# A change to a kernel

A Trainium2 kernel in raw Bass. Each change is traced through the code before it is run; then its result is given, and at the end why.

## The inputs

From the reference program:

~~~python
D_MODEL = 1024
BATCH = 1
SEQ = 512
DEPTH = 2
MLA_HEADS = 4
QK_NOPE_DIM = 128
QK_ROPE_DIM = 64
QK_HEAD_DIM = QK_NOPE_DIM + QK_ROPE_DIM
V_HEAD_DIM = 128
Q_LORA_RANK = 256
KV_LORA_RANK = 128
ROPE_THETA = 10000.0
SB_HEADS = 4
SB_HEAD_DIM = 128
D_FF = 2816
CONV_WIDTH = 3
BLOCK_Q = 128
SUB = 16
N_SUB = BLOCK_Q // SUB
EPS = 1e-6
N_MOD = 6
MLA_WIDTH = MLA_HEADS * V_HEAD_DIM
SB_WIDTH = SB_HEADS * SB_HEAD_DIM
IN_SPLITS = (Q_LORA_RANK, KV_LORA_RANK, QK_ROPE_DIM, SB_WIDTH, SB_WIDTH, SB_WIDTH, D_MODEL, D_MODEL)
D_IN = sum(IN_SPLITS)
IN_SPLIT_POINTS = [sum(IN_SPLITS[:i + 1]) for i in range(len(IN_SPLITS) - 1)]
CTX_LEN = 256
GRID_W = 64
N_MIXERS = 2
N_HEADS = 16
N_KV_HEADS = 4
HEAD_DIM = D_MODEL // N_HEADS
KV_GROUP = N_HEADS // N_KV_HEADS
ROPE_PAIRS_PER_AXIS = HEAD_DIM // 4
Q_BLOCK = 128
CONV_WIDTH_2 = 31
CONV_PAD = CONV_WIDTH_2 // 2
D_FF_2 = (((8 * D_MODEL + 2) // 3 + 255) // 256) * 256
N_CONV_LAYERS = (DEPTH + N_MIXERS - 1) // N_MIXERS
def setup_inputs(seed=0):
    out = dict(first_inputs(seed))
    for name, value in second_inputs(seed + 1).items():
        if name != "x":
            out[name + "_2"] = value
    return out
def setup_inputs(seed=0):
    import zlib
    import numpy as np
    out = dict(_drawn_inputs(seed))
    spreads = {}
    factors = {'g_norm1': 8.0,
     'b_in': 6.863,
     'g_q_lat': 8.0,
     'g_kv_lat': 8.0,
     'g_q_head': 8.0,
     'g_k_head': 8.0,
     'g_norm2': 6.708,
     'b_conv': 6.88,
     'conv_b_pw1_2': 64.0,
     'conv_b_dw_2': 200.0,
     'conv_ln_g_2': 23.632,
     'conv_ln_b_2': 64.0,
     'conv_b_pw2_2': 64.0,
     'attn_q_g_2': 64.0,
     'attn_k_g_2': 64.0,
     'ctx_2': 4.085,
     'c_ctx_2': 4.177,
     'b_mod_2': 8.0,
     'norm_g_2': 6.834,
     'conv_w_pw1_2': 2.775,
     'conv_w_dw_2': 2.767,
     'attn_wq_2': 2.731,
     'attn_wk_2': 2.722}
    for name, (base, spread) in spreads.items():
        noise = np.random.default_rng([zlib.crc32(name.encode()), seed]).standard_normal(out[name].shape)
        drawn = base * np.exp(spread * noise) if base else spread * noise
        out[name] = __import__('jax').numpy.asarray(drawn.astype(out[name].dtype))
    for name, factor in factors.items():
        out[name] = (out[name] * factor).astype(out[name].dtype)
    return out
~~~

## The kernel

This version passes the check below. Parts that the changes do not touch are left out, as marked.

~~~python
import math
import numpy as np
import concourse.bass as bass
from concourse import mybir
ALU = mybir.AluOpType
ACT = mybir.ActivationFunctionType
AX = mybir.AxisListType
F32 = mybir.dt.float32
F32R = mybir.dt.float32r
I32 = mybir.dt.int32
P = 128
EPS = 1e-6
# ... lines 13 to 15 left out
class Tally:
# ... lines 17 to 25 left out
    def mark(self, name, *event, by=1):
        self.raised[name] = self.raised.get(name, 0) + by
        assert (name, event) not in self.at, (name, event)
        self.at[name, event] = self.raised[name]
        return self.sems[name], by
    def ready(self, name, *event):
        if self.known is None:
            return self.sems[name], self.at.get((name, event), 1)
        return self.sems[name], self.known[name, event]
# ... lines 35 to 59 left out
def write(nc, a, out, tally):
    mark, ready = tally.mark, tally.ready
    _, SEQ, D = a["x"].shape
    CTX = a["ctx_2"].shape[1]
    DEPTH = a["w_in"].shape[0]
    KD = D // P
# ... lines 66 to 76 left out
    CUTS = np.cumsum([0, 256, 128, 64, 512, 512, 512, D, D]).tolist()
    C_QL, C_KV, C_KR, C_Q, C_K, C_V, C_GM, C_GS, _ = CUTS
# ... lines 79 to 87 left out
    RAW, WS, TM = 3, 3, 3
    raw = [sb(f"raw{i}", [8 * P]) for i in range(RAW)]
# ... lines 90 to 108 left out
    MOD = {(b, l): sb(f"mod{b}_{l}", [6 * KD, b]) for b in (1, 2) for l in range(DEPTH)}
    DER = {(b, l): sb(f"der{b}_{l}", [4 * KD, b]) for b in (1, 2) for l in range(DEPTH)}
    vec_at, vec_rows = {}, []
    def vector(name, src, n, dup=False):
# ... lines 113 to 140 left out
    VEC = sum(r[1] for r in vec_rows)
# ... lines 142 to 146 left out
    def const(name, lo=0, n=None):
# ... lines 148 to 166 left out
    pos_i = at("pos_i", 24, [SEQ], I32)
# ... lines 168 to 195 left out
    JT = [nc.alloc_sbuf_tensor_at(f"both_tmp{i}", [P, SPAN], F32, offset=int(kc_base + 3136 * i)) for i in range(TM)]
    TMP = {**{("one", i): x for i, x in enumerate(TB)}, **{("both", i): x for i, x in enumerate(JT)}}
    SL = [nc.alloc_sbuf_tensor_at(f"both_gate{i}", [P, BOTH], F32, offset=int(tmp_base + 4 * BOTH * i)) for i in range(2)]
    U = [at(f"U{i}", 3.25 * i, [SPAN + 2 * PAD]) for i in range(2)]
    CV = at("CV", 6.5, [KD, SPAN])
    late = [at(f"late{i}", 31 + 3.125 * i, [SPAN]) for i in range(2)]
    prod = [at(f"prod{i}", 37.25 + 3.125 * i, [SPAN]) for i in range(3)]
    diag = at("diag", 46.75, [PE_TAPS, P])
    F_GROUPS = [(lo, min(lo + 4, FC)) for lo in range(0, FC, 4)]
    gb_h, gb_l = at("gb_h", 0, [4, BOTH], F32R), at("gb_l", 12, [4, BOTH], F32R)
    YB = at("YB", 24, [KD, BOTH])
    vt_c = [at(f"vt_c{i}", 16 + i, [CTX]) for i in range(2)]
    KT = (SEQ + CTX) // P
    V_BLOCKS = ((0, 1), (1, 0), (3, 4), (4, 3))
    q_parts = at("q_parts", 0, [2 * KD, SEQ], F32R)
    k_hi, k_lo = at("k_hi", 32, [KVH, SEQ + CTX], F32R), at("k_lo", 44, [KVH, SEQ + CTX], F32R)
    v_hi, v_lo = at("v_hi", 56, [KT, KVH + 2, HD], F32R), at("v_lo", 65, [KT, KVH + 2, HD], F32R)
    heads_in = [at(f"heads_in{i}", 74 + 2 * i, [SEQ]) for i in range(3)] + [spare]
    p2 = [nc.alloc_sbuf_tensor_at(f"p2{i}", [P, SEQ + CTX], F32, offset=int(hl_base + 8 * KB + 3 * KB * i)) for i in range(2)]
    p2 += [at(f"p2{i}", 74 + 3 * (i - 2), [SEQ + CTX]) for i in (2, 3)]
    p2.append(nc.alloc_sbuf_tensor_at("p24", [P, SEQ + CTX], F32, offset=int(tmp_base)))
    rs2 = [small[:, 32 + i:33 + i] for i in range(5)]
    ri2 = [small[:, 40 + i:41 + i] for i in range(5)]
    pt2_hi = [nc.alloc_sbuf_tensor_at(f"pt2_hi{i}", [P, KT, 2 * P], F32R, offset=int(hl_base - (16 - 6 * i) * KB)) for i in range(2)]
    pt2_lo = [nc.alloc_sbuf_tensor_at(f"pt2_lo{i}", [P, KT, 2 * P], F32R, offset=int(hl_base - (4 - 6 * i) * KB)) for i in range(2)]
    y2_h, y2_l = (q_parts[:, :, :].rearrange("p (j e) n -> p j e n", e=2)[:, :, e, :] for e in range(2))
    Y2 = at("Y2", 32, [KD, SEQ])
    x_out = [at(f"x_out{i}", 24 + 4 * i, [D]) for i in range(QT)]
    mx = [small[:, i:i + 1] for i in range(3)]
    nm = [small[:, 8 + i:9 + i] for i in range(3)]
    rs = [small[:, 16 + i:17 + i] for i in range(3)]
    ri = [small[:, 24 + i:25 + i] for i in range(3)]
    PS = nc.alloc_psum_tensor("PS", [P, 8, 512], F32)
    pieces = [], []
    for row, n, src, dup in vec_rows:
        while n:
            k = min(n, P - row % P)
            o = stage[row % P:row % P + k, row // P, :]
            to = pieces[row >= P]
            if dup:
                to.extend([(o[:, 0:64], src), (o[:, 64:128], src)])
            else:
                to.append((o, src[0:k, :]))
                src = src[k:, :]
            row, n = row + k, n - k
    for n in (["bank_full%d" % b for b in range(8)] + ["bank_free%d" % b for b in range(8)]
              + ["raw_in%d" % r for r in range(RAW)]
              + ["w0_in%d" % i for i in range(4)] + SIGNALS):
        tally.sems[n] = nc.alloc_semaphore(n)
    bank_of, use_of, uses = tally.banks, {}, {}
    holder, turn_of = {}, {"work": 0}
    slabs, split_no, release = [], {}, {}
    def full(job):
        return ready("bank_full%d" % bank_of[job], *job)
    def free(job):
        return tally.sems["bank_free%d" % bank_of[job]], use_of[job]
    def fill(job):
        return mark("bank_full%d" % bank_of[job], *job)
    def empty(job):
        return tally.sems["bank_free%d" % bank_of[job]], 1
    def bank(job, n=SEQ):
        if n > SEQ:
            return banks2(job, n)
        return PS[:, bank_of[job], 0:n]
    def banks2(job, n):
        b = bank_of[job]
        return PS[:, b:b + 2, :].rearrange("p b n -> p (b n)")[:, 0:n]
    MOD_BLOCKS = 6 * D // MOD_COLS
    mod_units, mod_events, mods_at = [], [], {}
    sums_over = {}
    attention_jobs = ([("k2", "x", g) for g in range(KVH)] + [("v2", "x", i) for i in range(2)]
                      + [("q2", "x", j) for j in range(KD)])
    CTX_HEADS = KVH + 2
    def stream(job):
        tag = job[1]
        if not isinstance(tag, tuple):
            return "x"
        return tag[1][-1] if tag[0] == "post" else "c" if tag[-1] == "c" else "x"
    def h_of(tag):
        if tag[-1] != "c":
            return Hh, Hl
        return HC[0 if tag[0:2] == ("n", 1) else 56]
    def head_in(job):
        return heads_in[attention_jobs.index(job) % len(heads_in)]
    def head_in_free(job):
        return full(("turned", *job)) if job[0] == "v2" else ready("low_parts", job)
    WARM = 8
    def by_pool(key):
        return key[0] in BLOCK_1_SLABS or key[0:2] == ("dn", 1)
    def low_ready(key):
        return ready("w_low_pool" if by_pool(key) else "w_low", key)
    block_cm = nc.Block()
    block = block_cm.__enter__()
    NS = {"x": SEQ, "c": CTX}
    @block.tensor
    def _(pe):
        def begin(job, ring="work"):
# ... lines 293 to 298 left out
            else:
                b, size = {"stat": 6, "mod": 7}[ring], 1
# ... lines 301 to 308 left out
        def slab(key, src, k, w, kind="split"):
            slabs.append((key, src if isinstance(src, list) else [(0, w, src)], k, w, kind))
            split_no[key] = len(split_no)
            pe.wait_ge(*low_ready(key))
            i = split_no[key] % WS
# ... lines 314 to 328 left out
        def linear(job, key, src, n):
            begin(job)
            w = slab(key, k_p(src), KD, src.shape[1])
            tally.h_reader[0] = job
            gemm(job, w, Hh, Hl, n).then_inc(*fill(job))
            release[key] = full(job)
            mods()
        def both(job, w, i, cols, x, c, first, last, streams="xc"):
            b, wh, wl = bank_of[job], w[0][:, i, cols], w[1][:, i, cols]
            for o, src, one in ((PS[:, b, :], x, "x"), (PS[:, b + 1, 0:CTX], c, "c")):
                if one in streams:
                    mm = three(o, wh, wl, src[0], src[1], first, last)
            return mm
        def linear_both(job, src, c_tag, kind="split"):
# ... lines 343 to 350 left out
        def linear_pair_both(tag, *two):
# ... lines 352 to 359 left out
            for s, t in (("x", tag), ("c", c_tag)):
                for i in range(KD):
                    pe.wait_ge(*ready("h_low", t, i))
                    for (job, _, _), w in zip(two, ws):
# ... lines 364 to 368 left out
        def linear_pair(tag, n, *two):
# ... lines 370 to 375 left out
            for i in range(KD):
                pe.wait_ge(*ready("h_low", tag, i))
                for (job, _, _), w in zip(two, ws):
# ... lines 379 to 385 left out
        def stat(job, parts, n, matrix="ones"):
            for ev, lo, hi, first, final in parts:
                if first:
                    begin(job, "stat" if stream(job) == "x" else "mod")
                pe.wait_ge(*ready("squares", ev))
                i = len(tally.squares) % 2
                tally.squares.append(ev)
                mm = pe.matmul(bank(job, n), const(matrix)[lo:hi, :], SQ[i][lo:hi, 0:n], start=first, stop=final,
                               skip_group_check=True)
                if final:
                    mm.then_inc(*fill(job))
                    tally.square_free[ev] = lambda: full(job)
                else:
                    mm.then_inc(*mark("squares_used", ev))
                    tally.square_free[ev] = lambda ev=ev: ready("squares_used", ev)
        def norm_stat(tag, c, n):
            stat(("ss", tag), [((tag, c), 0, P, c == 0, c == KD - 1)], n)
            if c == KD - 1 and stream(("ss", tag)) == "x":
                keep_warm()
# ... lines 405 to 408 left out
        def keep_warm(count=WARM):
            b = turn_of["work"]
            turn_of["work"] = (b + 1) % 6
            if holder.get(b):
                pe.wait_ge(*free(holder[b]))
            holder[b] = None
            for _ in range(count):
                pe.matmul(PS[:, b, :], const("ident"), cst[:, 0:512], start=True, stop=True)
# ... lines 417 to 441 left out
        def mods():
            pace[0] += 1
            if queue and pace[0] % pace[1] == 0:
                what, block_of, r = queue.pop(0)
                if what == "rows":
                    pe.wait_ge(*ready("mod_w_in", block_of, r))
                    mm = mod_rows(block_of, r, mod_w)
                    if r == KD - 1:
                        mm.then_inc(*fill(("mod", *block_of)))
                        mod_events.append(("row", block_of, len(slabs) + 3))
                    else:
                        mm.then_inc(*mark("mod_w_used", block_of, r))
                    mod_units.append((block_of, r, len(slabs)))
                elif what == "turn":
                    mod_turn(block_of)
                    mod_events.append(("column", block_of, len(slabs) + 3))
        def load_x(s):
            n = NS[s]
            for c in range(KD):
                job = ("x_t", s, c)
                begin(job)
                if c == 0:
                    pe.wait_ge(*ready("x_in", s))
                for t in range(n // P):
                    mm = pe.transpose(bank(job)[:, t * P:(t + 1) * P], xin[s][:, t, c * P:(c + 1) * P], const("ident"))
                mm.then_inc(*fill(job))
# ... lines 468 to 478 left out
        def ffn_both():
            tag, w2 = ("f", 0, "x"), a["ffn_w2_2"][0]
            for lo, hi in F_GROUPS:
                for f in range(lo, hi):
# ... lines 483 to 488 left out
                for j in range(KD):
                    key = ("dn_both", lo, j - j % 2, "w")
                    if j % 2 == 0:
                        w = slab(key, k_p(w2[lo * P:hi * P, j * P:(j + 2) * P]), hi - lo, 2 * P)
                    job = ("dn_both", lo, j)
                    begin(job, "pair")
                    for f in range(lo, hi):
# ... lines 496 to 498 left out
                        mm = both(job, w, f - lo, slice(j % 2 * P, (j % 2 + 1) * P), (g[0][0], g[1][0]), (g[0][1], g[1][1]),
                                  f == lo, f == hi - 1)
                    mm.then_inc(*fill(job))
                    release[key] = full(job)
                    if hi == FC and j > 0:
                        norm_stats(("post", ("ffn", 0, "x")), j - 1)
            norm_stats(("post", ("ffn", 0, "x")), KD - 1)
        def down(name, w_src, half, n, stat_tag):
            for j in range(KD):
                job = (*name, half, j)
                begin(job)
                for p, (lo, hi) in enumerate(PARTS):
                    key = (*job, p)
                    w = slab(key, k_p(w_src[(half * FH + lo) * P:(half * FH + hi) * P, j * P:(j + 1) * P]), hi - lo, P)
                    if j == 0:
                        pe.wait_ge(*ready("g_low", *name, half * FH + hi - 1))
                    mm = gemm(job, w, g_h[:, lo:hi, :], g_l[:, lo:hi, :], n, start=p == 0, stop=p == 1)
                    if p == 0:
                        mm.then_inc(*mark("w_used", key))
                        release[key] = ready("w_used", key)
                        mods()
                mm.then_inc(*fill(job))
                release[key] = full(job)
# ... lines 522 to 526 left out
        def conv_both():
# ... lines 528 to 536 left out
            for c in range(KD):
                for s, ring in (("x", "stat"), ("c", "mod")):
# ... lines 539 to 545 left out
            keep_warm(4)
            for s in ("x", "c"):
                pre(("ln", s), NS[s])
# ... lines 549 to 567 left out
        def pre(tag, n):
            for c in range(KD):
                norm_stat(tag, c, n)
        def attention_inputs():
# ... lines 572 to 575 left out
            stat(("ss", *jobs[0]), [(jobs[0], 0, P, True, True)], SEQ, "blocks")
            for i in range(2, len(jobs) + 2):
                if i < len(jobs):
                    name, _, g = job = jobs[i]
# ... lines 580 to 586 left out
                if one < len(jobs):
# ... lines 588 to 590 left out
                    else:
                        stat(("ss", *jobs[one]), [(jobs[one], 0, P, True, True)], SEQ, "blocks")
                if 0 <= i - CTX_HEADS < KVH:
                    ctx_key_stat(i - CTX_HEADS)
                if jobs[two][0] != "v2":
                    name, _, g = jobs[two]
# ... lines 597 to 601 left out
        def ctx_key_stat(g):
            stat(("ss", "k2", "c", g), [(("k2", "c", g), 0, P, True, True)], CTX, "blocks")
# ... lines 604 to 611 left out
        def latents(l):
            w_in, tag = a["w_in"][l], ("n1", l)
# ... lines 614 to 618 left out
            stat(("ss", "kv", l), [(("kv", l), 0, P, True, True)], SEQ)
            stat(("ss", "ql", l), [(("ql", l, j), 0, P, j == 0, j == QL - 1) for j in range(QL)], SEQ)
            for j in range(HEADS):
                linear(("q", l, j), ("q", l, j), w_in[:, C_Q + j * P:C_Q + (j + 1) * P], SEQ)
        def up_latents(l):
            key = ("ukv", l)
            w = slab(key, a["w_ukv"][l].rearrange("p (k c) -> p k c", k=1), 1, 2 * HEADS * P)
# ... lines 626 to 640 left out
            release[key] = full(job)
            W = NOPE + ROPE
            for pair in range(2):
                key = ("uq", l, pair)
                src = k_p(a["w_uq"][l][:, pair * 2 * W:(pair + 1) * 2 * W])
                w = slab(key, [(0, P, src[:, :, 0:P]), (P, 2 * P, src[:, :, W:W + P]),
# ... lines 647 to 657 left out
                release[key] = full(job)
        def keys_and_head_stats(l):
            w_in, tag = a["w_in"][l], ("n1", l)
            for i in range(2 * HEADS):
# ... lines 662 to 670 left out
                stat(("ss", side, l, h), [((side + "n", l, h), 0, P, True, False),
# ... lines 672 to 679 left out
        def stick_breaking(l):
# ... lines 681 to 717 left out
            mods_at["stick", l] = len(slabs)
# ... lines 719 to 722 left out
        def mla(l):
# ... lines 724 to 742 left out
            def pv(n, h, i):
                job = ("ym", l, h)
                if i == 0:
                    begin(job, "stat")
# ... lines 747 to 761 left out
        def merge(l):
            w_in, tag = a["w_in"][l], ("n1", l)
            for p in range(KD // 2):
# ... lines 765 to 767 left out
                for b, w_src, yh, yl in (("bm", "w_branch_mla", yml_h, yml_l), ("bs", "w_branch_sb", ysb_h, ysb_l)):
                    key = (b, l, p)
                    w = slab(key, k_p(a[w_src][l][:, 2 * p * P:(2 * p + 2) * P]), HEADS, 2 * P)
# ... lines 771 to 776 left out
                    release[key] = full(job)
                    mods()
        def ffn_1(l):
            tag = ("n2", l)
            for half in range(2):
# ... lines 782 to 788 left out
                down(("dn", 1, l, "x"), a["w_down"][l], half, SEQ,
                     ("n1", l + 1) if l + 1 < DEPTH else ("n", 0, "x"))
                if l == 1 and half == 0:
                    mods_at["load c"] = len(slabs)
                    load_x("c")
# ... lines 794 to 822 left out
                    mm.then_inc(*fill(rest))
            def pv(u):
                h, half = u // 2, u % 2
                job, g = ("y2", h), h * KVH // G_HEADS
                if half == 0:
                    begin(job, "mod")
                pe.wait_ge(*free(("pt2", h, 2 * half + 1)))
                pe.wait_ge(*free(("pt2_ctx", u)))
                b0 = V_BLOCKS[g][h % 2]
                o = bank(job)[:, half * 2 * P:(half + 1) * 2 * P]
                for kb in range(KT):
                    vh, vl = (v[:, kb, b0:b0 + 2, :].rearrange("p b d -> p (b d)") for v in (v_hi, v_lo))
                    ph, pl = pt2_hi[u % 2][:, kb, :], pt2_lo[u % 2][:, kb, :]
                    pe.matmul(o, vh, ph, start=kb == 0, stop=False, skip_group_check=True)
                    pe.matmul(o, vh, pl, start=False, stop=False, skip_group_check=True)
                    mm = pe.matmul(o, vl, ph, start=False, stop=kb == KT - 1, skip_group_check=True)
                mm.then_inc(*(fill(job) if half == 1 else mark("pt2_used", u)))
            for n in range(len(tiles) + 7):
                if n < len(tiles):
                    scores(n, *tiles[n])
                if n >= 8 and n % 2 == 0:
                    pv((n - 8) // 2)
                if 0 <= n - 4 < len(tiles):
                    turn(n - 4, *tiles[n - 4])
            for j in range(KD):
                job = ("wo2", j)
                begin(job)
                w = slab(job, k_p(a["attn_wo_2"][0, :, j * P:(j + 1) * P]), KD, P)
                if j == 0:
                    pe.wait_ge(*free(("y2", G_HEADS - 1)))
                gemm(job, w, y2_h, y2_l, SEQ).then_inc(*fill(job))
                release[job] = full(job)
                if j > 0:
                    norm_stat(("post", ("att", "x")), j - 1, SEQ)
            norm_stat(("post", ("att", "x")), KD - 1, SEQ)
        def vec_columns(tiles, event):
            pe.wait_ge(*ready(event))
            for v0 in range(tiles[0], tiles[-1] + 1, 4):
                job = ("vec", v0)
                begin(job)
                for v in range(v0, min(v0 + 4, tiles[-1] + 1)):
                    rows = min(P, VEC - v * P)
                    mm = pe.transpose(bank(job)[:, (v - v0) * P:(v - v0) * P + rows], stage[0:rows, v, :],
                                      const("ident")[0:rows, 0:rows])
                mm.then_inc(*fill(job))
# ... lines 868 to 876 stand in the diff
        mod_turn((1, 0, 0))
        pe.wait_ge(*ready("c_act", 2))
        start_mods(1, 0, 2)
        for l in range(DEPTH):
            latents(l)
            up_latents(l)
            keys_and_head_stats(l)
            stick_breaking(l)
            mla(l)
            merge(l)
            if l == 0:
                start_mods(1, 1, 3)
            for j in range(KD):
                job = ("wo", l, j)
                begin(job)
                w = slab(job, k_p(a["w_out"][l][:, j * P:(j + 1) * P]), KD, P)
                if j == 0:
                    pe.wait_ge(*ready("merged_low", l, KD - 1))
                gemm(job, w, mg_h, mg_l, SEQ).then_inc(*fill(job))
                release[job] = full(job)
                mods()
                if j > 0:
                    norm_stat(("n2", l), j - 1, SEQ)
            norm_stat(("n2", l), KD - 1, SEQ)
            ffn_1(l)
            if l == 0:
                start_mods(2, 0, 2)
                start_mods(2, 1, 2)
        assert not queue, queue
        pre(("n", 0, "c"), CTX)
        conv_both()
        for s in ("x", "c"):
            pre(("f", 0, s), NS[s])
        ffn_both()
        for s in ("x", "c"):
            pre(("n", 1, s), NS[s])
        attention_inputs()
        gqa_attend()
        pre(("f", 1, "x"), SEQ)
        ffn_2(1, "x")
        for t in range(QT):
            for half in range(2):
                job = ("out_t", t, half)
                begin(job)
                if t == 0 and half == 0:
                    pe.wait_ge(*ready("x_new", ("ffn", 1, "x"), KD - 1))
# ... lines 923 to 926 left out
    def first_slab(tag):
        return {"n1": ("kv", tag[1]), "n2": ("up", tag[1], 0, 0), "f": ("up1", *tag[1:], 0), "ln": ("pw2", tag[1], 0),
                "n": (("pw1a", "k2")[tag[1]] if tag[0] == "n" else "", tag[-1], 0)}[tag[0]]
    def slabs_ahead(key, done):
        while done[0] <= min(split_no[key] + 2, len(slabs) - 1):
            yield slabs[done[0]][0], done[0] % WS
            done[0] += 1
    def halves(slab, src, dst):
        _, _, k, w, kind = slab
        if kind != "twice":
            return src[:, 0:k * w], dst[:, 0:k * w]
        return (src[:, 0:k * w].rearrange("p (k c) -> p k c", k=k).unsqueeze(2).broadcast_to([P, k, 2, w]),
                dst[:, 0:2 * k * w].rearrange("p (k e c) -> p k e c", k=k, e=2))
    @block.vector
    def _(dve):
        keys = [s[0] for s in slabs]
        done = [0]
        slab_of = {s[0]: s for s in slabs}
        number = {s[0]: i for i, s in enumerate(slabs)}
        chain_n = [0]
        last = {"mod_t": None}
# ... lines 948 to 955 left out
        def ahead(key):
            for k, i in slabs_ahead(key, done):
                mod_work(done[0])
                if by_pool(k):
                    continue
                src, high = halves(slab_of[k], raw[number[k] % RAW], Wh[i])
                _, low = halves(slab_of[k], raw[number[k] % RAW], Wl[i])
                dve.wait_ge(*ready("w_high", k))
                dve.tensor_tensor(low, src, high.bitcast(F32), ALU.subtract).then_inc(*mark("w_low", k))
        def mod_work(slab_n):
            while mod_events and mod_events[0][2] <= slab_n:
                what, block_of, _ = mod_events.pop(0)
# ... lines 968 to 971 left out
        def mod_row_out(block_of):
            job = ("mod", *block_of)
            dve.wait_ge(*full(job))
            if last["mod_t"]:
                dve.wait_ge(*full(last["mod_t"]))
            last["mod_t"] = ("mod_t", *block_of)
# ... lines 978 to 1016 left out
        def norm_to_h(tag, n, g, sh, gains=None, ring="one"):
            s = stream(("ss", tag))
            high, lo = h_of(tag)
            rstd(("ss", tag), n, D)
# ... lines 1021 to 1039 left out
        def mod_out(b, l):
# ... lines 1041 to 1045 left out
            for v, (lo, hi) in parts.items():
                for i, part, g, plus in (((0, 1, ("g1", l), True), (1, 4, ("g2", l), True)) if b == 1 else
                                         ((0, 1, 0, True), (1, 4, 2, True), (2, 2, 1, False), (3, 5, 3, False))):
                    if lo <= part < hi:
# ... lines 1050 to 1056 left out
        def low_of(o, hi, i, n, name, *event):
            tmp_free[i] = after(dve.tensor_tensor(o, TMP[i][:, 0:n], hi.bitcast(F32), ALU.subtract), name, *event)
        def post_norm(tag, n, src, gg, ring="one"):
            s = tag[-1]
            rstd(("ss", ("post", tag)), n, D)
# ... lines 1062 to 1080 left out
        def conv_both():
# ... lines 1082 to 1132 left out
            for s in ("x", "c"):
                tag, n, slot = ("ln", s), NS[s], {}
                high, lo = h_of(tag)
                rstd(("ss", tag), n, D)
# ... lines 1137 to 1150 left out
        def ffn_both():
            norms_to_h("f", 0)
            for lo, hi in F_GROUPS:
                for f in range(lo, hi):
# ... lines 1155 to 1211 left out
        def attention_inputs():
# ... lines 1213 to 1215 left out
            for i in range(len(jobs) + 3):
# ... lines 1217 to 1226 left out
                if 2 <= i < len(jobs) + 2 and jobs[i - 2][0] != "v2":
                    name, _, g = jobs[i - 2]
# ... lines 1229 to 1241 left out
        def low_parts(job):
            name, _, g = job
# ... lines 1244 to 1253 left out
        def head_norm(job, n):
            name, s, g = job
            x = head_in(job)[:, :] if s == "x" else k_ctx[:, g, :]
            rstd(("ss", *job), n, HD)
            sr["x"] = after(scaled(x, x, vec("q_g" if name == "q2" else "k_g"), n), "head_scaled", *job)
        def vec_columns(tiles):
            for v0 in range(tiles[0], tiles[-1] + 1, 4):
                job = ("vec", v0)
                lo, hi = v0 * P, min(v0 + 4, tiles[-1] + 1) * P
                hi = min(hi, VEC)
                dve.wait_ge(*full(job))
                dve.tensor_copy(vcols[:, lo:hi], bank(job, hi - lo)).then_inc(*empty(job))
# ... lines 1266 to 1275 left out
        dve.wait_ge(*ready("pos_in"))
        dve.wait_ge(*ready("const_in"))
        t = own(dve.tensor_copy(angle[:, :], pos_i[:, :]))
# ... lines 1279 to 1299 left out
        for l in range(DEPTH):
            norm_to_h(("n1", l), SEQ, lambda c: col(1, l, "x", 6, c), lambda c: col(1, l, "x", 0, c),
# ... lines 1302 to 1308 left out
            rstd(("ss", "kv", l), SEQ, P)
# ... lines 1310 to 1314 left out
            rstd(("ss", "ql", l), SEQ, QL * P)
# ... lines 1316 to 1328 left out
            for i in range(2 * HEADS):
# ... lines 1330 to 1334 left out
                rstd(("ss", side, l, h), SEQ, NOPE + ROPE)
# ... lines 1336 to 1345 left out
            for pair in range(0, HEADS, 2):
# ... lines 1347 to 1365 left out
                for h in heads:
                    for i, (lo, n) in enumerate(((0, 512), (off[1], 512), (off[2], 256))):
# ... lines 1368 to 1517 left out
    def _(act):
        keys = [s[0] for s in slabs]
        slab_of = {s[0]: s for s in slabs}
        number = {s[0]: i for i, s in enumerate(slabs)}
# ... lines 1522 to 1526 left out
        def ahead(key):
            for k, i in slabs_ahead(key, done):
                n = number[k]
                src, high = halves(slab_of[k], raw[n % RAW], Wh[i])
                act.wait_ge(*ready("raw_in%d" % (n % RAW), k))
                if done[0] >= WS:
                    act.wait_ge(*release[keys[done[0] - WS]])
                act.activation(high, src, ACT.Copy).then_inc(*mark("w_high", k))
# ... lines 1535 to 1548 left out
        def square(event, src, n, rows=slice(0, P)):
# ... lines 1550 to 1571 left out
        def norm_to_h(tag, n, sh, between=None):
            root(("ss", tag), n)
            if stream(("ss", tag)) == "x":
# ... lines 1575 to 1583 left out
        def norms_to_h(kind, l, ctx_ready):
            x, c = (kind, l, "x"), (kind, l, "c")
            what = 3 if kind == "f" else 0
            norm_to_h(x, SEQ, lambda j: col(2, l, "x", what, j), lambda: squares_of_x(c, CTX, ctx_ready))
            norm_to_h(c, CTX, lambda j: col(2, l, "c", what, j))
        def squares_of_x(tag, n, ready_of):
            for c in range(KD):
                act.wait_ge(*ready_of(c))
                square((tag, c), XS["c" if tag[-1] == "c" else "x"][:, c, 0:n], n)
        def conv_both():
            norms_to_h("n", 0, lambda c: free(("x_t", "c", c)))
# ... lines 1595 to 1625 left out
            for s in ("x", "c"):
# ... lines 1627 to 1629 left out
                root(("ss", ("ln", s)), NS[s])
# ... lines 1631 to 1644 left out
            for s in ("x", "c"):
                root(("ss", ("post", ("conv", s))), NS[s])
# ... lines 1647 to 1649 left out
        def ffn_both():
            norms_to_h("f", 0, lambda c: ready("x_new", ("conv", "c"), c))
            for lo, hi in F_GROUPS:
                for f in range(lo, hi):
# ... lines 1654 to 1663 left out
                for j in range(KD):
# ... lines 1665 to 1669 left out
                    elif hi == FC:
                        act.wait_ge(*free(job))
                        squares_of_y(("ffn", 0), j)
            for s in ("x", "c"):
                root(("ss", ("post", ("ffn", 0, s))), NS[s])
        def high_of(o, event, n, name, *e):
            act.activation(o, tb(event)[:, 0:n], ACT.Copy).then_inc(*mark(name, *e))
        def ffn_2(l, s):
# ... lines 1678 to 1700 left out
            root(("ss", ("post", ("ffn", l, s))), n)
        def attention_inputs():
            norms_to_h("n", 1, lambda c: ready("x_new", ("ffn", 0, "c"), c))
            jobs = attention_jobs
            for i in range(len(jobs) + 3):
                g = i - CTX_HEADS
                if 0 <= g < KVH:
                    square(("k2", "c", g), k_ctx[:, g, :], CTX)
                if i < len(jobs):
                    name, _, c = job = jobs[i]
                    ahead(job)
                    o = head_in(job)[:, :]
                    if i >= len(heads_in):
                        act.wait_ge(*head_in_free(jobs[i - len(heads_in)]))
                    if name != "q2":
                        act.wait_ge(*full(job))
                        act.activation(k_ctx[:, c, :] if name == "k2" else vt_c[c][:, :], bank(job, BOTH)[:, SEQ:], ACT.Copy)
                    evict(job, o, SEQ)
                    if name != "v2":
                        act.wait_ge(*free(job))
                        square(job, o, SEQ)
                if 1 <= i <= len(jobs):
                    if jobs[i - 1][0] != "v2":
                        root(("ss", *jobs[i - 1]), SEQ)
                    else:
                        c = jobs[i - 1][-1]
                        turned = ("turned", *jobs[i - 1])
                        act.wait_ge(*full(turned))
                        act.activation(v_hi[:, 0:QT, 3 * c:3 * c + 2, :],
                                       bank(turned).rearrange("p (t g d) -> p t g d", t=QT, g=2), ACT.Copy)\
                           .then_inc(*mark("v_high", c))
                if 0 <= g < KVH:
                    root(("ss", "k2", "c", g), CTX)
                if i >= 3 and jobs[i - 3][0] != "v2":
                    high_parts(jobs[i - 3])
        def high_parts(job):
            name, _, g = job
            src = head_in(job)
            act.wait_ge(*ready("rotated", ("swap2", name, g)))
            if name == "k2":
                i = act.activation(k_hi[:, g, 0:SEQ], src[:, :], ACT.Copy)
            else:
                for e in range(2):
                    i = act.activation(q_parts[e * HD:(e + 1) * HD, 2 * g + e, :], src[e * HD:(e + 1) * HD, :], ACT.Copy)
            i.then_inc(*mark("high_parts", job))
        for i, (o, src) in enumerate(pieces[0]):
            act.dma_start(o, src).then_inc(*mark("vec_in", *([i] if i + 1 < len(pieces[0]) else []), by=16))
        act.wait_ge(*ready("c_in"))
        for b in (1, 2):
            act.activation(cact[b][:, :, :], cvec[b][:, :, :].rearrange("p v k -> p k v"), ACT.Silu).then_inc(*mark("c_act", b))
        def load_x(s):
# ... lines 1752 to 1763 stand in the diff
            ahead(("kv", l))
            evict(("kv", l), kv[:, :], SEQ, ACT.Identity, b_in(C_KV))
            ahead(("kr", l))
            evict(("kr", l), kr0[:, :], SEQ, ACT.Identity, vec(("b_kr", l)))
            for j in range(QL):
                ahead(("ql", l, j))
                evict(("ql", l, j), ql[:, j, :], SEQ, ACT.Identity, b_in(C_QL + j * P))
            act.wait_ge(*free(("kv", l)))
            square(("kv", l), kv[:, :], SEQ)
            for j in range(QL):
                act.wait_ge(*free(("ql", l, j)))
                square(("ql", l, j), ql[:, j, :], SEQ)
            root(("ss", "kv", l), SEQ)
            def sb_query(j):
                ahead(("q", l, j))
                evict(("q", l, j), q_sb[:, j, :], SEQ, ACT.Identity, b_in(C_Q + j * P))
            act.wait_ge(*ready("kv_scaled", l))
            high_of(kv_h[:, :], ("kv", l), SEQ, "kv_high", l)
            sb_query(0)
            root(("ss", "ql", l), SEQ)
            sb_query(1)
            for j in range(QL):
                act.wait_ge(*ready("ql_scaled", l, j))
                high_of(ql_h[:, j, :], ("ql", l, j), SEQ, "ql_high", l, j)
                sb_query(2 + j)
            ahead(("ukv", l))
            for h in range(HEADS):
                evict(("kn", l, h), kn[:, h, :], SEQ)
            for pair in range(2):
                ahead(("uq", l, pair))
                for h in (2 * pair, 2 * pair + 1):
                    evict(("qn", l, h), qn[:, h, :], SEQ)
                evict(("qr", l, pair), qr[:, pair, :], SEQ)
            for i in range(2 * HEADS):
                side, h = ("k", "q")[i // HEADS], i % HEADS
                half = slice((h % 2) * ROPE, (h % 2 + 1) * ROPE)
                ahead((("k", l, i) if i < HEADS else ("v", l, i - HEADS)))
                act.wait_ge(*free((side + "n", l, h)))
                square((side + "n", l, h), (kn if side == "k" else qn)[:, h, :], SEQ)
                act.wait_ge(*free(("kr", l) if side == "k" else ("qr", l, h // 2)))
                square((side + "r", l, h), kr0[half, :] if side == "k" else qr[half, h // 2, :], SEQ, half)
                if i < HEADS:
                    evict(("k", l, i), k_sb[:, i, :], SEQ, ACT.Identity, b_in(C_K + i * P))
                else:
                    h = i - HEADS
# ... lines 1809 to 1811 left out
                root(("ss", side, l, h), SEQ)
# ... lines 1813 to 1851 left out
            for p in range(KD // 2):
                for j in (2 * p, 2 * p + 1):
                    for g, (name, c0) in enumerate((("gm", C_GM), ("gs", C_GS))):
# ... lines 1855 to 1869 left out
            for half in range(2):
# ... lines 1871 to 1886 left out
                for j in range(KD):
# ... lines 1888 to 1890 left out
                    if half == 1:
                        act.wait_ge(*free(job))
                        square((("n1", l + 1) if l + 1 < DEPTH else ("n", 0, "x"), j), X[:, j, :], SEQ)
                if l == 1 and half == 0:
                    load_x("c")
        conv_both()
        squares_of_x(("f", 0, "x"), SEQ, lambda c: ready("x_new", ("conv", "x"), c))
        ffn_both()
        squares_of_x(("n", 1, "x"), SEQ, lambda c: ready("x_new", ("ffn", 0, "x"), c))
# ... lines 1900 to 1933 left out
        root(("ss", ("post", ("att", "x"))), SEQ)
        squares_of_x(("f", 1, "x"), SEQ, lambda c: ready("x_new", ("att", "x"), c))
# ... lines 1936 to 1939 left out
    def _(pool):
        for i, (o, src) in enumerate(pieces[1]):
            pool.dma_start(o, src).then_inc(*mark("vec_in_rest", *([i] if i + 1 < len(pieces[1]) else []), by=16))
        for d, one in enumerate(slabs):
            if not by_pool(one[0]):
                break
            src, high = halves(one, raw[d % RAW], Wh[d % WS])
            _, low = halves(one, raw[d % RAW], Wl[d % WS])
            pool.wait_ge(*ready("w_high", one[0]))
            pool.tensor_tensor(low, src, high.bitcast(F32), ALU.subtract).then_inc(*mark("w_low_pool", one[0]))
        for j in range(KD):
            for k in range(LATE_SUMS):
                m = j * LATE_SUMS + k
                pool.wait_ge(*(ready("tap_product", j, k) if k < LATE_SUMS - 1 else free(("taps", j))))
                if k > 0:
                    pool.wait_ge(*ready("late_taps", j, k - 1))
                o = late[j % 2][:, :]
                pool.tensor_tensor(o, o, prod[m % 3][:, :], ALU.add).then_inc(*mark("late_taps", j, k))
        def own(inst, *event):
            inst.then_inc(*mark("ctx_parts", *event))
            return ready("ctx_parts", *event)
        pool.wait_ge(*ready("x_new", ("ffn", 0, "x"), KD - 1))
        pool.wait_ge(*ready("head_scaled", "k2", "c", KVH - 1))
        pool.wait_ge(*free(("turned", "v2", "c", 1)))
        k = own(pool.tensor_copy(k_hi[:, :, SEQ:], k_ctx[:, :, :]), "k")
        pool.wait_ge(*k)
        pool.tensor_tensor(k_lo[:, :, SEQ:], k_ctx[:, :, :], k_hi[:, :, SEQ:].bitcast(F32), ALU.subtract)
        for c in range(2):
            v = v_ctx[:, :, c * P:(c + 1) * P].rearrange("p t (g d) -> p t g d", g=2)
            for o, src in ((slice(3 * c, 3 * c + 2), v), (slice(3 * c + 2, 3 * c + 3), v[:, :, 0:1, :])):
                v_h = own(pool.tensor_copy(v_hi[:, QT:, o, :], src), "v", c, o.start)
                pool.wait_ge(*v_h)
                i = pool.tensor_tensor(v_lo[:, QT:, o, :], src, v_hi[:, QT:, o, :].bitcast(F32), ALU.subtract)
        own(i)
        for n in range(G_HEADS * QT):
            h, i = divmod(n, QT)
            pool.wait_ge(*ready("sum_inverse", n))
            pool.tensor_scalar(p2[n % 5][:, :], p2[n % 5][:, :], ri2[n % 5], None, ALU.mult)\
                .then_inc(*mark("p2_scaled", h, i))
    @block.sync
    def _(sp):
        def load_x(s):
            for t in range(NS[s] // P):
                last = t == NS[s] // P - 1
                sp.dma_start(xin[s][:, t, :], (a["x"] if s == "x" else a["ctx_2"])[0, t * P:(t + 1) * P, :])\
                  .then_inc(*mark("x_in", s, *([] if last else [t]), by=16))
        cv_in = lambda o, v: (o, v.rearrange("(p t) -> p t", t=KD))
        sp.dma_start(cst[:, :], cst_dram[:, :]).then_inc(*mark("const_in", by=16))
        loads = [cv_in(cvec[2][:, 0, :], a["c_2"][0]), cv_in(cvec[2][:, 1, :], a["c_ctx_2"]),
# ... lines 1989 to 2000 stand in the diff
                block_of, r, _ = unit = mod_units.pop(0)
                if before:
                    sp.wait_ge(*(full(("mod", *before[0])) if before[1] == KD - 1 else ready("mod_w_used", *before[0:2])))
                before = unit
                b, l, c0 = block_of[0], block_of[1], block_of[2] * MOD_COLS
                w_mod = (a["w_ada"] if b == 1 else a["w_mod_2"])[l, :, c0:c0 + MOD_COLS]
                sp.dma_start(mod_w[:, :], w_mod.rearrange("(p t) c -> p t c", t=KD)[:, r, :])\
                  .then_inc(*mark("mod_w_in", block_of, r, by=16))
            if key == ("up", DEPTH - 1, 0, 1):
                sp.wait_ge(*full(("wo", DEPTH - 1, KD - 1)))
                load_x("c")
            if key == ("up", DEPTH - 1, 0, 0):
                sp.wait_ge(*ready("rotated", ("swap", "q", DEPTH - 1, 1)))
                sp.dma_start(turnC[:, :], turn_dram[:, 0:SEQ]).then_inc(*mark("turn_in", 0, by=16))
# ... lines 2015 to 2024 stand in the diff
            sp.dma_start(out[0, t * P:(t + 1) * P, :], x_out[t][:, :]).then_inc(*mark("stored", t, by=16))
        sp.wait_ge(*ready("stored", QT - 1))
    block_cm.__exit__(None, None, None)
BLOCK_1_SLABS = set("kv kr ql q ukv uq k v gm gs bm bs wo up".split())
SIGNALS = """const_in vec_in vec_in_rest mod_w_in mod_w_used c_in pos_in x_in turn_in c_act angle sines
w_high w_low w_low_pool w_used squares squares_used stat_ln stat_y h_pre h_high h_low x_new
conv tap_product late_taps diag centred ln_pre
g_high g_low hidden gate conv_last rotated kr_scaled qr_scaled kv_scaled kv_high kv_low ql_scaled ql_high
ql_low minus_abs log_part log_terms stick_w ysb_high neg_max p_scaled pt_used ym_high merged merged_high
merged_low head_scaled high_parts low_parts ctx_parts v_high v_low pt2_high neg_max2 p2_scaled sum_inverse pt2_used y2_high stored dve_chain act_chain""".split()
NAMES = ("x c positions w_ada b_ada g_norm1 w_in b_in g_q_lat w_uq g_kv_lat w_ukv g_q_head g_k_head w_branch_mla "
         "w_branch_sb w_out g_norm2 w_up w_conv b_conv w_down c_2 ctx_2 c_ctx_2 w_mod_2 b_mod_2 norm_g_2 "
         "conv_w_pw1_2 conv_b_pw1_2 conv_w_dw_2 conv_b_dw_2 conv_ln_g_2 conv_ln_b_2 conv_w_pw2_2 conv_b_pw2_2 "
         "attn_wq_2 attn_wk_2 attn_wv_2 attn_wo_2 attn_q_g_2 attn_k_g_2 ffn_w1_2 ffn_w3_2 ffn_w2_2").split()
def kernel(**inputs):
    import concourse.bacc as bacc
    from concourse.bass_utils import run_bass_kernel_spmd
    arrays = {n: np.ascontiguousarray(inputs[n]) for n in NAMES}
    known = None
    for _ in range(2):
        nc = bacc.Bacc("TRN2", target_bir_lowering=False, num_devices=1)
        t = {n: nc.dram_tensor("in_" + n, v.shape, mybir.dt.from_np(v.dtype), kind="ExternalInput").ap()
             for n, v in arrays.items()}
        out = nc.dram_tensor("out", arrays["x"].shape, F32, kind="ExternalOutput").ap()
        tally = Tally(known)
        write(nc, t, out, tally)
        known = tally.at
    r = run_bass_kernel_spmd(nc, [{"in_" + n: v for n, v in arrays.items()}], core_ids=[0])
    return r.results[0]["out"]
~~~

## The check

Each version is built for the chip and then run in the instruction-level simulator with its race detector on. The run must end, and the outputs must be finite and agree with the reference within bounds. A version can fail by a data race, a semaphore race, a deadlock, NaN or inf, wrong values, a read of memory that it has not written, or a refusal by the build. The simulator fills memory that was never written with NaN and refuses most reads of bytes that still belong to an earlier tile.

## Change 1, to the kernel above

~~~diff
--- before.py
+++ after.py
@@ -868,9 +868,13 @@
         pe.wait_ge(*ready("const_in"))
         vec_columns(range(1), "vec_in")
         load_x("x")
-        pre(("n1", 0), SEQ)
         pe.wait_ge(*ready("c_act", 1))
         for r in range(KD):
+            if r == 2:
+                for c in range(KD):
+                    stat(("ss", ("n1", 0)), [((("n1", 0), c), 0, P, c == 0, c == KD - 1)], SEQ)
+            if r > 2:
+                keep_warm(2)
             pe.wait_ge(*ready("w0_in%d" % (r // 2), *([r] if r % 2 == 0 else [])))
             mm = mod_rows((1, 0, 0), r, w0[r])
         mm.then_inc(*fill(("mod", 1, 0, 0)))
@@ -1752,12 +1756,11 @@
             n = NS[s]
             for c in range(KD):
                 evict(("x_t", s, c), XS[s][:, c, 0:n], n)
-        load_x("x")
-        ahead(keys[0])
-        squares_of_x(("n1", 0), SEQ, lambda c: free(("x_t", "x", c)))
         act.wait_ge(*ready("angle"))
         own(act.activation(turnC[:, :], angle[:, :], ACT.Sin, scale=0.5))
         act.activation(turnS[:, :], angle[:, :], ACT.Sin).then_inc(*mark("sines"))
+        load_x("x")
+        squares_of_x(("n1", 0), SEQ, lambda c: free(("x_t", "x", c)))
         for l in range(DEPTH):
             b_in = lambda c: vec(("b_in", l), c // P) if c < C_KR else vec(("b_rest", l), (c - C_Q) // P)
             norm_to_h(("n1", l), SEQ, lambda c: col(1, l, "x", 0, c))
@@ -1989,12 +1992,19 @@
                  cv_in(cvec[1][:, 0, :], a["c"][0])]
         for i, (o, src) in enumerate(loads):
             sp.dma_start(o, src).then_inc(*mark("c_in", *([] if i == 2 else [i]), by=16))
+        sp.dma_start(pos_i[:, :], a["positions"][0:1, :].broadcast_to([P, SEQ])).then_inc(*mark("pos_in", by=16))
+        load_x("x")
+        def load_slab(n, src, k, w, key):
+            o = raw[n % RAW][:, 0:k * w].rearrange("p (k c) -> p k c", k=k)
+            for lo, hi, piece in src:
+                last = [] if hi == w else [lo]
+                sp.dma_start(o[:, :, lo:hi], piece).then_inc(*mark("raw_in%d" % (n % RAW), key, *last, by=16))
         for r in range(KD):
+            if r == KD - 1:
+                for n, (key, src, k, w, _) in enumerate(slabs[0:2]):
+                    load_slab(n, src, k, w, key)
             sp.dma_start(w0[r][:, :], a["w_ada"][0, :, 0:FIRST].rearrange("(p t) c -> p t c", t=KD)[:, r, :])\
               .then_inc(*mark("w0_in%d" % (r // 2), *([r] if r % 2 == 0 else []), by=16))
-            if r == 1:
-                load_x("x")
-        sp.dma_start(pos_i[:, :], a["positions"][0:1, :].broadcast_to([P, SEQ])).then_inc(*mark("pos_in", by=16))
         before = None
         for n, (key, src, k, w, kind) in enumerate(slabs):
             while mod_units and n >= (before[2] + 5 if before else 4):
@@ -2015,10 +2025,8 @@
                 sp.dma_start(turnS[:, :], turn_dram[:, SEQ:2 * SEQ]).then_inc(*mark("turn_in", by=16))
             if n >= RAW:
                 sp.wait_ge(*low_ready(slabs[n - RAW][0]))
-            o = raw[n % RAW][:, 0:k * w].rearrange("p (k c) -> p k c", k=k)
-            for lo, hi, piece in src:
-                last = [] if hi == w else [lo]
-                sp.dma_start(o[:, :, lo:hi], piece).then_inc(*mark("raw_in%d" % (n % RAW), key, *last, by=16))
+            if n >= 2:
+                load_slab(n, src, k, w, key)
         for t in range(QT):
             for half in range(2):
                 sp.wait_ge(*free(("out_t", t, half)))
~~~

### Trace

1. The hunks in order.
 - PE start: `pre(("n1", 0), SEQ)` goes. The eight `stat` calls now sit inside the `mod_rows` loop at r == 2, and `keep_warm(2)` runs at r = 3..7. This touches bank 6, the work banks, SQ and `squares`.
 - ACT start: both `Sin` activations move ahead of `load_x("x")`, and `ahead(keys[0])` goes. This touches turnC, turnS, X, SQ, Wh[0..2] and `w_high`.
 - SP start: `pos_i`, then x, are issued before every w0 load. Slabs 0 and 1 are issued before w0[7]. `load_slab` is new.
 - SP loop: only n >= 2 loads its slab there.

2. Is the statistic the same? `pre` called `norm_stat`, which passes `[((tag, c), 0, P, c == 0, c == KD - 1)]`. The new call passes `(("n1", 0), c)` with the same rows and flags, so event names match the ones ACT marks through `square((tag, c), ...)`. For the job `("ss", ("n1", 0))`, `stream` sees tag[-1] = 0 and returns "x", so ring "stat" and bank 6 are used. The only difference is that the trailing `keep_warm()` of 8 matmuls is absent, and nothing reads those results.

3. Does the statistic break the open modulation group? mod_rows r = 0 and 1 have run and the group is open. The printed map is `{"stat": 6, "mod": 7}`. The body of `mod_rows` is left out, so its bank is not printed. PSUM clearing by a first matmul covers only its own 2 KiB bank, so start=True in bank 6 leaves a group in bank 7 intact. The old code had the group open only after the statistic; here the two overlap, but in different banks if ring "mod" holds the job, as its name says.

4. `keep_warm` banks. `vec` takes work bank 0, and x_t 0..7 take 1, 2, 3, 4, 5, 0, 1, 2, if the ring starts at 0 with single banks (`turn_of = {"work": 0}`). The turn is then 3.
 - r = 3: bank 3, holder x_t 2. r = 4: bank 4, x_t 3. r = 5: bank 5, x_t 4. r = 6: bank 0, x_t 5. r = 7: bank 1, x_t 6.
 - Each passes `pe.wait_ge(*free(holder[b]))` before writing, so ACT's evict has read the bank.
 - `holder[b] = None` then lets a later PE job skip the wait. PE to PE is safe there because matmuls start and complete in program order.
 - The turn ends at 2; formerly it ended at 4. A rotated ring changes which bank each later job gets, but waits are formed from `bank_of` and `use_of`. The bodies that pick pairs are left out; both values are even.

5. Is `mm` still right at `mm.then_inc(*fill(("mod", 1, 0, 0)))`? In the last trip r = 7, `keep_warm(2)` comes first and `mm = mod_rows(...)` last. `stat` and `keep_warm` keep their own locals. The increment lands on the last row's matmul.

6. Is there a cycle at start-up? PE x_t 6 needs bank 1 freed by ACT's evict of x_t 0. ACT now first waits `ready("angle")`. DVE raises that after `vec_columns`, if placed first, and after `pos_in` and `const_in`. `vec` needs only PE's first transpose, which precedes `load_x`. `pos_in` is issued by SP with no wait before it. So angle arrives without x_t 6.
 PE then reaches `c_act`, raised by ACT before the Sin pair, then w0 0 and 1, then the squares. ACT squares 0 and 1 fill SQ's two slots. Square 2 waits for PE's use of square 0, and PE is in the statistic loop by then, needing only w0_in0 and c_act. The chain closes at c = 7.
 DVE's lines 1279 to 1299 are left out. The wait for the modulation row presumably comes after angle, since `pos_in` is waited for at the head of that section; the printed lines show no earlier wait on it.

7. Waits lost with `ahead(keys[0])`. It split slabs 0, 1 and 2. `done` now stays 0 until a later ahead; the first one for `("kv", 0)` yields everything up to split_no + 2 = 2, in the same order. Slab 0 is then raw_in0, slab 1 raw_in1, slab 2 raw_in2, and Pool's `w_high` waits meet them in order. The PE waits `low_ready(key)` in `slab`. PE has no slab before the latents, so it cannot block the squares that ACT needs to get there.

8. SP loads of slabs 0 and 1. `slabs` is complete since the tensor block is traced first, and the tuple is `(key, src, k, w, kind)`. The call `load_slab(n, src, k, w, key)` matches the signature. The loop over n = 0, 1 skips the second load by `if n >= 2`, so `mark`'s duplicate assertion is not met. Slab 3 still waits `low_ready(slabs[0][0])` before refilling raw[0] and raising raw_in0. In the old order slabs 0 and 1 were issued with no wait either, so raw cannot overlap w0, xin or pos_i in flight without having raced already.

9. Shared semaphores. `w0_in3` is raised by r = 6 and r = 7 with the slab DMAs between. Only full 16s mean landed, and for r = 6 the wait is for 16 while r = 7 may be in flight. DMA completion is not FIFO, so this wait is weak on silicon, yet the pair and its order on that queue are unchanged from the version that passes. The new DMAs raise other semaphores (`raw_in0`, `raw_in1`). `x_in` is waited at 64, the total of x's four loads, `pos_in` has a single raise.

10. Moved writes on ACT. Could turnC or turnS share bytes with xin, since the Sin writes no longer follow the x_t evictions? Their allocations are in lines left out, so this is not settled. What is printed: turnC and turnS are live through block 1 and reloaded only near `("up", DEPTH - 1, 0, 0)`, just before xin["c"] is loaded, which points to separate homes. X and SQ written later than `sines` could meet only DVE's handling of the sines; its scratch is also left out. angle at 26 and pos_i at 24 were written by DVE and SP with no order against X before, so those are disjoint from X. turnC's input is `angle`, waited for by the same line as before.

11. Weighing. Names, counts, banks and waits of the moved pieces agree, and no cycle appears. The riskiest new access is the extra PE writing of work banks between modulation rows, closed by `pe.wait_ge(*free(holder[b]))`; the remaining doubt is the unseen placement of turnC and turnS relative to xin. The forecast is a pass.

Verdict before the run: it passes the check (chance of passing: 83 in 100).

### Result

The version failed with a semaphore race.

~~~text
SemaphoreRace: PE (I-206) waits for semaphore $119 w0_in0 >= 16, which can be met by SP (I-27716) (incremented it to 16) and also by SP (I-27717) (incremented it to 32): on hardware the wait may pass after either.
~~~

## Trying a fix

PE's wait at r == 0 asks `w0_in0` for 16. SP's I-27716 (r = 0) raises it to 16 and I-27717 (r = 1) to 32; both may be in flight, so partial increments of each can fill the count. In the version that passed, x followed w0[1], and ACT's `ahead(keys[0])` waited on slab loads queued behind every w0 load before the squares reached PE; this likely kept the pairs ordered. Change 1 puts x first, drops that `ahead` and moves the rows before the statistic. Step 9 dismissed the weak pair at r = 6 as unchanged. The waits at r = 2, 4 and 6 on `w0_in1` to `w0_in3` have the same slip. A repair must let no uncounted increment meet a wait. Waiting for each pair's total, 32, does so without more semaphores.

~~~diff
--- before.py
+++ after.py
@@ -876,5 +876,5 @@
             if r > 2:
                 keep_warm(2)
-            pe.wait_ge(*ready("w0_in%d" % (r // 2), *([r] if r % 2 == 0 else [])))
+            pe.wait_ge(*ready("w0_in%d" % (r // 2)))
             mm = mod_rows((1, 0, 0), r, w0[r])
         mm.then_inc(*fill(("mod", 1, 0, 0)))
~~~

Each `w0_in` semaphore is raised twice, and every wait now counts both increments, so none is left to race. The event without an index exists, marked at odd r. SP issues all eight w0 loads and slabs 0 and 1 without waiting for PE, so the wait at r == 6 for w0[7] closes no cycle. What remains is the unseen placement of turnC and turnS against xin, and the left-out DVE lines before `angle`, which a first fault may have hidden. Chance of passing: 82 in 100.

The patched version passed the check.

The run confirms that waiting for each pair's total removes the race; it was not run on a chip. The patch closes the fault but adds more order than needed: `mod_rows` for row 0 now also waits for row 1, and likewise in each pair, giving up that overlap. The try says the change "moves the rows before the statistic"; only rows 0 and 1 precede it. The message named one pair, so the other three waits were not shown racing alone.

## Why change 1 failed

Under a wait for at least a count, an increment that the wait did not count is safe when it is ordered after the wait, or after the increments that the wait counted; it can race only when it is ordered after neither. In change 1 SP issues w0[1] right behind w0[0] with no wait between them, so its increment is ordered after neither. Before the change the squares that PE had waited for, marked by ACT after `ahead(keys[0])` had waited on loads queued behind every w0 load, protected these lines, and for the first pair `x_in` was also issued after both rows. That a later load's completion covered earlier ones in the checker is inferred from the pass. A chip could be harmed: the Trainium skill's DMA page says two DMAs in flight on one semaphore can fill the count together before the first has landed, so `mod_rows` may read stale weights.

The trace in hindsight. Step 9 met the hazard and dismissed it. It called the wait at 16 "weak on silicon, yet the pair and its order on that queue are unchanged from the version that passes". The pair was unchanged; what PE had already waited for was not, and that was never compared. Step 9 also looked only at `w0_in3`, while the first trip of the loop fails first.

Step 7 considered the removed `ahead(keys[0])` only for the slab split and for blocking. Step 6 wrote that PE reaches "w0 0 and 1, then the squares", which already showed the old chain reversed. Step 1 recorded x moving ahead of every w0 load, but no step asked what `x_in` had covered. Step 11 then named the placement of turnC and turnS as the remaining doubt and forecast a pass, leaving out the weak wait that step 9 had found.

The total of 64 for x's four loads on `x_in` in step 9 recounts correctly. The passing run of the patched version showed no fault from the doubt in step 10 over turnC and turnS.

To carry over. When a change moves loads or waits around DMAs that share a semaphore, check for each wait below the total what the waiting engine already knows of the later increments. A removed wait on another engine may have supplied that knowledge through a chain.
